# A change to a kernel

A Trainium2 kernel in raw Bass. Each change is traced through the code before it is run; then its result is given, and at the end why.

## The inputs

From the reference program:

~~~python
D_MODEL = 2048
BATCH = 1
SEQ = 512
DEPTH = 1
DEC_BATCH = 1
DEC_SEQ = 32
PAST_LEN = 256
CHUNK = 64
EPS = 1e-6
D_CONV = D_MODEL // 2
CONV_WIDTH = 31
CONV_STATE = CONV_WIDTH - 1
N_HEADS = 8
D_HEAD = 64
D_VHEAD = 2 * D_HEAD
D_ATTN = N_HEADS * D_VHEAD
ROPE_THETA = 10000.0
Q_BLOCK = 128
NEG_INF = -1e30
PEER_HEADS = 8
PEER_NKEYS = 128
PEER_EXPERTS = PEER_NKEYS * PEER_NKEYS
PEER_DKEY = 128
PEER_TOPK = 16
PEER_BLOCK = 128
OFF_GLU_A = 0
OFF_GLU_B = OFF_GLU_A + D_CONV
OFF_Q = OFF_GLU_B + D_CONV
OFF_K = OFF_Q + N_HEADS * 2 * D_HEAD
OFF_V = OFF_K + N_HEADS * 2 * D_HEAD
OFF_GATE_C = OFF_V + D_ATTN
OFF_GATE_A = OFF_GATE_C + D_MODEL
D_IN_PROJ = OFF_GATE_A + D_MODEL
kernel_name = "hybrid_conformer_diffattn_peer_stream_step"
_drawn_inputs = setup_inputs
def setup_inputs(seed: int = 0) -> dict:
    key = jax.random.key(seed)
    ks = jax.random.split(key, 32)
    nrm = jax.random.normal
    f = jnp.float32
    L = DEPTH
    return {
        'x_prompt': nrm(ks[0], (BATCH, SEQ, D_MODEL), f),
        'x_sample': nrm(ks[1], (DEC_BATCH, DEC_SEQ, D_MODEL), f),
        'cache_attn_k': nrm(ks[2], (L, DEC_BATCH, PAST_LEN, N_HEADS, 2, D_HEAD), f),
        'cache_attn_v': nrm(ks[3], (L, DEC_BATCH, PAST_LEN, N_HEADS, D_VHEAD), f),
        'state_conv': nrm(ks[4], (L, DEC_BATCH, CONV_STATE, D_CONV), f) * 0.5,
        'norm1_g': 1.0 + 0.02 * nrm(ks[5], (L, D_MODEL), f),
        'w_in': nrm(ks[6], (L, D_MODEL, D_IN_PROJ), f) * D_MODEL ** -0.5,
        'conv_dw_w': nrm(ks[7], (L, CONV_WIDTH, D_CONV), f) * CONV_WIDTH ** -0.5,
        'conv_dw_b': 0.02 * nrm(ks[8], (L, D_CONV), f),
        'conv_ln_g': 1.0 + 0.02 * nrm(ks[9], (L, D_CONV), f),
        'conv_ln_b': 0.02 * nrm(ks[10], (L, D_CONV), f),
        'w_conv_out': nrm(ks[11], (L, D_CONV, D_MODEL), f) * D_CONV ** -0.5,
        'q_norm_g': 1.0 + 0.02 * nrm(ks[12], (L, D_HEAD), f),
        'k_norm_g': 1.0 + 0.02 * nrm(ks[13], (L, D_HEAD), f),
        'lambda_q1': 0.1 * nrm(ks[14], (L, D_HEAD), f),
        'lambda_k1': 0.1 * nrm(ks[15], (L, D_HEAD), f),
        'lambda_q2': 0.1 * nrm(ks[16], (L, D_HEAD), f),
        'lambda_k2': 0.1 * nrm(ks[17], (L, D_HEAD), f),
        'subln_g': 1.0 + 0.02 * nrm(ks[18], (L, D_VHEAD), f),
        'w_attn_out': nrm(ks[19], (L, D_ATTN, D_MODEL), f) * D_ATTN ** -0.5,
        'w_out': nrm(ks[20], (L, D_MODEL, D_MODEL), f) * D_MODEL ** -0.5,
        'norm2_g': 1.0 + 0.02 * nrm(ks[21], (L, D_MODEL), f),
        'peer_wq': nrm(ks[22], (L, D_MODEL, PEER_HEADS * PEER_DKEY), f) * D_MODEL ** -0.5,
        'peer_k1': nrm(ks[23], (L, PEER_NKEYS, PEER_DKEY // 2), f) * (PEER_DKEY // 2) ** -0.5,
        'peer_k2': nrm(ks[24], (L, PEER_NKEYS, PEER_DKEY // 2), f) * (PEER_DKEY // 2) ** -0.5,
        'peer_u': nrm(ks[25], (L, PEER_EXPERTS, D_MODEL), f) * D_MODEL ** -0.5,
        'peer_v': nrm(ks[26], (L, PEER_EXPERTS, D_MODEL), f) * 0.5,
    }
def setup_inputs(seed=0):
    import zlib
    import numpy as np
    out = dict(_drawn_inputs(seed))
    spreads = {}
    factors = {'conv_ln_g': 7.93,
     'conv_ln_b': 8.538,
     'lambda_q1': 3.953,
     'subln_g': 2.691,
     'q_norm_g': 2.923,
     'k_norm_g': 2.78,
     'norm2_g': 2.754}
    for name, (base, spread) in spreads.items():
        noise = np.random.default_rng([zlib.crc32(name.encode()), seed]).standard_normal(out[name].shape)
        drawn = base * np.exp(spread * noise) if base else spread * noise
        out[name] = __import__('jax').numpy.asarray(drawn.astype(out[name].dtype))
    for name, factor in factors.items():
        out[name] = (out[name] * factor).astype(out[name].dtype)
    return out
~~~

## The kernel

This version passes the check below. Parts that the changes do not touch are left out, as marked.

~~~python
import numpy as np
import concourse.bass as bass
from concourse import mybir
from concourse.alu_op_type import AluOpType as ALU
from contextlib import ExitStack
F32 = mybir.dt.float32
F32R = mybir.dt.float32r
U32 = mybir.dt.uint32
ACT = mybir.ActivationFunctionType
AX = mybir.AxisListType
P = 128
TP, TS = 512, 32
# ... lines 13 to 15 left out
DM = 2048
NH = 8
DH = 64
KD = DM // P
# ... lines 20 to 26 left out
NKEY = 128
UNITW = 2048
NZ, NA, NC_, NO, NQ, NU, NV = 72, 8, 8, 16, 8, 128, 128
# ... lines 30 to 32 left out
U_PU = U_PQ + NQ
U_PV = U_PU + NU
# ... lines 35 to 38 left out
GRP = 8
NGRP = NKEY // GRP
GB = 16
GT = 128
BT = 32
NT = T - GT - BT
A0, B0 = T - GT, NT
BG = P // BT
NGB = NT // GB
SA = NKEY
SB = NKEY // BG
SLOTS = SA + SB
TAIL_DOTS = (2, 2, 2, 2, 2, 1, 1, 1, 1, 1, 1)
V_SLOTS = (8, 12, 12, 12) + (11, 10) * 5 + (11, 0)
NG = 3
# ... lines 54 to 60 left out
C_COS, C_SIN, C_ID, C_BLK, C_PERM, C_ONES, C_NEG, C_END = np.cumsum([0, TP, TP, P, P, P, P, 64]).tolist()
# ... lines 62 to 65 left out
class Count:
    def __init__(self, sem):
        self.sem, self.base, self.n = sem, 0, 0
    def by(self, ins, k=1):
        self.n += k
        return ins.then_inc(self.sem, k)
    def value(self):
        return self.base + self.n
    def loop(self, i, per):
        self.outer, self.per = self.base + self.n, per
        self.base, self.n = i * per + self.outer, 0
# ... lines 77 to 79 left out
def build(nc, w_all, x_t, consts, late, params, lams, keys_t, past_k, past_v, hist,
          y_t, k_t, v_n, cst_p, cst_s):
    ctx = ExitStack()
    with ctx:
# ... lines 84 to 94 left out
        BIG = 2 * KD * T * 4
# ... lines 96 to 168 left out
        gb = au.take("gb", [P, 2, NT])
# ... lines 170 to 172 left out
        w_g = au.take("w_g", [P, SLOTS])
# ... lines 174 to 199 left out
        g_st = aw.take("g_st", [P, 2, NKEY, GB])
# ... lines 201 to 204 left out
        acc = avx.take("acc", [P, KD, T])
        xg_res = Area(X0 + BIG - KD * (T - NT) * 4, KD * (T - NT) * 4).take("xg_res", [P, KD, T - NT])
        b_out = Area(X0 + BIG - KD * (T - NT) * 4, DM * 4).take("b_out", [P, DM])
        rows = [avy.take(f"rows{i}", [P, DM]) for i in range(2)] + [rows2]
        a_st = avy.take("a_st", [P, GRP, NT])
        gl_st = avy.take("gl_st", [P, NGB, GRP, GB])
        wt_hi = [a.take(f"wt_hi{i}", [P, GRP, NT], F32R) for i, a in enumerate((avy, avx))]
        wt_lo = [a.take(f"wt_lo{i}", [P, GRP, NT], F32R) for i, a in enumerate((avy, avx))]
        b_sum = avy.take("b_sum", [P, BT])
        PA = ctx.enter_context(nc.psum_tensor("PA", [P, 4, 512], F32))
        pair = [PA[:, 0:2, :], PA[:, 2:4, :]]
        ST = ctx.enter_context(nc.psum_tensor("ST", [P, 4, 512], F32))
        S, TO = ST[:, 0:2, :], ST[:, 2:4, :]
        h2_g = acc_g = PA[:, :, :].rearrange("p a n -> p (a n)")
        h2_bg = h2_b[:, :, :].rearrange("p a n -> p (a n)")
# ... lines 220 to 225 stand in the diff
        gate_scr = nc.dram_tensor("gate_scr", (2 * KD, P, T), F32, kind="Internal").ap()
        x2_scr = nc.dram_tensor("x2_scr", (KD, P, T), F32, kind="Internal").ap()
        a_scr = nc.dram_tensor("a_scr", (NKEY, P, T), F32, kind="Internal").ap()
        g_scr = nc.dram_tensor("g_scr", (NGB, P, NKEY, GB), F32, kind="Internal").ap()
# ... lines 230 to 232 left out
        v_rows = nc.dram_tensor("v_rows", (NGRP, GRP, P, DM), F32, kind="Internal").ap()
        def sem(name):
            return ctx.enter_context(nc.semaphore(name))
        w_loaded = [sem("w_loaded0"), sem("w_loaded1")]
        hi_ready, lo_ready = sem("hi_ready"), sem("lo_ready")
        lo_part = sem("lo_part")
        unit_done = sem("unit_done")
        tile_done = sem("tile_done")
# ... lines 241 to 263 left out
        ab_full, h2_scaled, h2_rounded = sem("ab_full"), sem("h2_scaled"), sem("h2_rounded")
        a_stored = [sem("a_stored0"), sem("a_stored1")]
        scores_ready, scores_taken, chosen, chosen_t, chosen_taken = (
            sem("scores_ready"), sem("scores_taken"), sem("chosen"), sem("chosen_t"), sem("chosen_taken"))
# ... lines 268 to 275 stand in the diff
        u_loaded, u_turned, u_stored = [sem("u_loaded0"), sem("u_loaded1")], sem("u_turned"), [sem("u_stored0"), sem("u_stored1")]
        c_stored, o_stored, c_loaded = sem("c_stored"), sem("o_stored"), sem("c_loaded")
        o_loaded = sem("o_loaded")
        h2t_ready, h2t_taken, a_g_ready = sem("h2t_ready"), sem("h2t_taken"), sem("a_g_ready")
        acc_g_ready, acc_g_turned, acc_g_added = sem("acc_g_ready"), sem("acc_g_turned"), sem("acc_g_added")
        acc_b_ready, acc_b_turned, b_sum_ready, h2b_spread = sem("acc_b_ready"), sem("acc_b_turned"), sem("b_sum_ready"), sem("h2b_spread")
        def slot(j):
            return j if j < SLOTS else (j - SLOTS + SA) % SLOTS
# ... lines 284 to 290 stand in the diff
        block = ctx.enter_context(nc.Block())
        @block.sync
        def _(sp):
            def load_w(pairno, slot):
                sp.dma_start(raw[:, slot, :], w_all[bass.ds(pairno * 2 + slot, 1)].rearrange("a p n -> p (a n)"))\
                    .then_inc(w_loaded[slot], 16)
            for s in (av_ready, conv_done, cstate_stored, norm_done, v_stored, tr_ready, exp_done, k_stored, sc_ready,
                      o_ready, at_ready, *gate_stored, *a_stored, *g_stored, *x2_stored,
                      *u_stored, c_stored, o_stored):
                sp.sem_inc(s, 1)
            for i in range(4):
                sp.dma_start(xs[:, 4 * i:4 * i + 4, :], x_t[:, 4 * i:4 * i + 4, :]).then_inc(x_loaded[i], 16)
                if i == 1:
                    load_w(0, 0)
            load_w(0, 1)
            def rows_at(v, g0, n):
                cols = DM // GRP
                sp.dma_start(v_rows[bass.ds(v + g0, 1), :, :, n * cols:(n + 1) * cols].rearrange("a c p j -> p (a c) j"),
                             w_all[bass.ds(v * GRP + (g0 * GRP + n + U_PV), 1)].rearrange("a p (c j) -> (a p) c j", c=GRP))\
# ... lines 310 to 317 left out
            def z_loads(hp):
                for r in range(2):
                    h = hp * 2 + r
                    for i in range(ZPH):
                        n = r * ZPH + i
                        sp.wait_ge(lo_ready, hp * (2 * ZPH) + (n + 1))
# ... lines 324 to 376 left out
            def merge_loads(v, gate0, tile0):
                for n in range(2):
                    sp.wait_ge(lo_ready, v * 2 + (n + 1 + NZ + tile0 // 2))
# ... lines 380 to 394 left out
            with sp.Fori(0, NO // 2) as v:
                for n in range(2):
                    for k in range(GRP // 4):
                        rows_at(v, NGRP // 4, n * (GRP // 4) + k)
                    sp.wait_ge(lo_ready, v * 2 + (n + 1 + U_OUT))
# ... lines 400 to 406 left out
            def pq_pu_loads(lo_, hi_, rows=None):
                with sp.Fori(lo_, hi_) as v:
                    for n in range(2):
                        if rows:
                            rows(v, n)
                        sp.wait_ge(lo_ready, v * 2 + (n + 1 + U_PQ))
# ... lines 413 to 420 left out
            for g in range(NGRP // 4):
                b0 = GRP + 4 * g
                pq_pu_loads(b0, b0 + 4, lambda v, n: rows_late(v - b0, 3 * NGRP // 4 + g, n))
            pq_pu_loads(GRP + NGRP, g_end)
            for s in g_stored:
                sp.wait_ge(s, 16 * NGB // 2 + 1)
            for s in a_stored:
# ... lines 428 to 430 left out
            def load_ag(g):
                sp.dma_start(a_st[:, :, :], a_scr[bass.ds(g * GRP, GRP), :, 0:NT].rearrange("c p n -> p c n"))\
                    .then_inc(al_loaded, 16)
                sp.dma_start(gl_st[:, :, :, :].rearrange("p b c n -> p b (c n)"),
                             g_scr[:, :, bass.ds(g * GRP, GRP), :].rearrange("b p c n -> p b (c n)"))\
                    .then_inc(gl_loaded, 16)
            def load_ag_part(n):
                c, b = slice(2 * n, 2 * n + 2), slice(n * NGB // 4, (n + 1) * NGB // 4)
                sp.dma_start(a_st[:, c, :], a_scr[c, :, 0:NT].rearrange("c p n -> p c n")).then_inc(ag0_loaded, 16)
                sp.dma_start(gl_st[:, b, :, :].rearrange("p b c n -> p b (c n)"),
                             g_scr[b, :, 0:GRP, :].rearrange("b p c n -> p b (c n)")).then_inc(ag0_loaded, 16)
            for v in range(g_end, (NQ + NU) // 2):
                for n in range(2):
                    if 2 <= 2 * (v - g_end) + n < 6:
                        load_ag_part(2 * (v - g_end) + n - 2)
                    sp.wait_ge(lo_ready, v * 2 + (n + 1 + U_PQ))
# ... lines 447 to 484 stand in the diff
            pool.memset(u[:, 0:HIST], 0.0).then_inc(u_zeroed, 1)
            def lo_whole(w, slot):
                pool.wait_ge(hi_ready, w + 1)
                pool.tensor_tensor(w_lo[:, slot, :], raw[:, slot, :], w_hi[:, slot, :].bitcast(F32), ALU.subtract)\
                    .then_inc(lo_ready, 1)
            def lo(w, slot, nth):
                pool.wait_ge(hi_ready, w + 1)
                for q in range(4):
                    cols = slice(q * UNITW // 4, (q + 1) * UNITW // 4)
                    ins = pool.tensor_tensor(w_lo[:, slot, cols], raw[:, slot, cols], w_hi[:, slot, cols].bitcast(F32), ALU.subtract)
                    if q < 3:
                        ins.then_inc(lo_part, 1)
                    else:
                        pool.wait_ge(lo_part, nth)
                        ins.then_inc(lo_ready, 1)
# ... lines 500 to 505 left out
            with pool.Fori(1, U_PU // 2 + 1) as v:
# ... lines 507 to 513 left out
            def fetch(j):
                if j >= NG:
                    pool.wait_ge(row_taken, j - NG + 1)
                table = u_rows.rearrange("c b i q n -> (c b i) (q n)") if j < SLOTS else v_rows.rearrange("g c p d -> (g c p) d")
                pool.indirect_dma_start(rows[j % NG][:, :], None, table,
                                        bass.IndirectOffsetOnAxis(v_idx[:, slot(j):slot(j) + 1], 0))\
                    .then_inc(row_loaded[j % NG], 16)
# ... lines 521 to 527 left out
            pool.wait_ge(rows_stored, 16 * NV)
# ... lines 529 to 531 left out
        def _(act):
# ... lines 533 to 536 left out
            act.sem_inc(ab_full, 2)
            def hi(pairno, slot):
                act.wait_ge(w_loaded[slot], pairno * 16 + 16)
                act.activation(w_hi[:, slot, :], raw[:, slot, :], ACT.Copy).then_inc(hi_ready, 1)
# ... lines 541 to 556 left out
            def z_slot(hp, r, i):
# ... lines 558 to 567 left out
                if i in (0, 1):
# ... lines 569 to 572 left out
                    act.activation(xg[:, :], zb[:, j, :], ACT.Copy, scale=par[:, P_QG + i:P_QG + i + 1]).then_inc(z_taken, 1)
# ... lines 574 to 590 left out
            def values_out(h):
# ... lines 592 to 594 left out
                act.activation(v_smp[0:TS, :], TO[0:TS, 1, 0:P], ACT.Copy).then_inc(v_ready, 1)
# ... lines 596 to 604 left out
            def att_at(g, i):
                act.wait_ge(tr_ready, g + 2)
                act.wait_ge(av_ready, g + 1)
                if i < QT:
                    act.activation(a_t[:, 0:(i + 1) * P], TO[:, 0, 0:(i + 1) * P], ACT.Copy).then_inc(at_ready, 1)
                else:
                    own.by(act.activation(a_t[:, 0:2 * TS], TO[:, 0, 0:2 * TS], ACT.Copy))
                    act.activation(a_t[0:TS, 2 * TS:3 * TS], TO[0:TS, 0, 2 * TS:3 * TS], ACT.Copy).then_inc(at_ready, 1)
            def att_o(h, g, i):
# ... lines 614 to 618 left out
                act.activation(oraw[:, i * P:i * P + w], TO[:, 1, 0:w], ACT.Copy).then_inc(o_ready, 1)
# ... lines 620 to 644 left out
            def merge_hi(v, n, unit0):
                act.wait_ge(tile_done, v * 4 + (2 * n + 2 + 2 * unit0))
# ... lines 647 to 676 left out
            for k in range(KD):
                act.wait_ge(h2_scaled, k + 1)
                act.activation(h2_hi[:, k, :], h2_s[:, k, :], ACT.Copy).then_inc(h2_rounded, 1)
# ... lines 680 to 685 left out
            def u_slot(v, n, src):
                m = v * 2 + n
                act.wait_ge(unit_done, m + (1 + NZ + NO + NQ))
                act.wait_ge(a_stored[n], v * 16 + 1)
                act.activation(gb[:, n, :], src[n], ACT.Gelu).then_inc(ab_full, 1)
                hi(v + (U_PU // 2 + 1), n)
                act.wait_ge(ab_full, m + 3)
                act.dma_start(a_scr[bass.ds(m, 1), :, 0:NT].rearrange("a p n -> p (a n)"), gb[:, n, :]).then_inc(a_stored[n], 16)
            for s in range(TT):
# ... lines 695 to 702 left out
                else:
# ... lines 704 to 706 left out
                    act.activation(i2_t[:, t0:t0 + w], S[:, 0, 2 * P:2 * P + w], ACT.Copy).then_inc(chosen_taken, 1)
# ... lines 708 to 722 left out
            for g in range(1, BG):
                act.dma_start(h2_b[g * BT:(g + 1) * BT, :, :], h2_b[0:BT, :, :]).then_inc(h2b_spread, 16)
            u_slot(TT * TOPK_UNITS // 2, 1, PD)
            def gate_copy(v, gq):
# ... lines 727 to 730 left out
                act.activation(g_st[:, b, :, t0:t0 + 4], ST[:, 2 + gq % 2, :].rearrange("p (c t) -> p c t", t=4), ACT.Copy)\
                    .then_inc(grp_taken, 1)
            v0 = U_G0 // 2
            with act.Fori(0, NGB // 2) as v:
                for b in range(2):
                    for i in range(BU):
                        gate_copy(v, 4 * b + i)
                        u_slot(v * BU + (v0 + (BU * b + i) // 2), (BU * b + i) % 2, PD)
# ... lines 739 to 741 left out
                                  g_st[:, b, :, :].rearrange("p c t -> p (c t)")).then_inc(g_stored[b], 16)
            v1 = v0 + NGB * BU // 2
            with act.Fori(0, NU // 2 - v1) as v:
                for n in range(2):
# ... lines 746 to 755 stand in the diff
            own = Count(dve_step)
            def settle():
                dve.wait_ge(dve_step, own.value())
            for s in (zb_full, m_taken, x2_ready, acc_added, grp_taken, u_turned):
# ... lines 760 to 763 left out
            for k in range(KD):
# ... lines 765 to 768 left out
                V.scalar_tensor_tensor(h_lo[:, k, :], xs[:, k, :], par[:, P_G1 + k:P_G1 + k + 1],
                                       h_hi[:, k, :].bitcast(F32), ALU.mult, ALU.subtract).then_inc(xlo_ready, 1)
# ... lines 771 to 773 left out
            V.tensor_reduce(sm[:, S_L:S_L + 2], lam_sb[:, 0:2, :], AX.X, ALU.add).then_inc(lam_ready, 1)
            dve.wait_ge(std_ready, 2)
            own.by(V.reciprocal(rs1[:, :], rs1[:, :]))
            own.by(V.tensor_tensor(sm[:, S_NLAM:S_NLAM + 1], sm[:, S_L + 3:S_L + 4], sm[:, S_L + 2:S_L + 3], ALU.subtract))
# ... lines 778 to 837 left out
            def att_mix(g, i):
# ... lines 839 to 846 left out
                V.scalar_tensor_tensor(e[0:pr, 0, 0:keys], e[0:pr, 1, 0:keys], sm[0:pr, S_C1:S_C1 + 1],
                                       e[0:pr, 0, 0:keys], ALU.mult, ALU.add).then_inc(a_ready, 1)
# ... lines 849 to 875 left out
            def o_norm(h):
# ... lines 877 to 885 left out
                V.scalar_tensor_tensor(o_lo_st[:, :], oraw[:, :], sub,
                                       ohi.bitcast(F32), ALU.mult, ALU.subtract).then_inc(norm_done, 1)
# ... lines 888 to 933 left out
            def att_tile(v, n, k):
                ct = v * 4 + (2 * n + k)
                dve.wait_ge(tile_done, ct + 1)
                dve.wait_ge(gt_loaded[k], v * 32 + (16 * n + 16))
                V.scalar_tensor_tensor(two(m1[:, bass.ds(ct, 1), :].rearrange("p a n -> p (a n)")), two(gt[:, k, :]), 1.0,
                                       PV[k], ALU.add, ALU.mult).then_inc(m_taken, 1)
# ... lines 940 to 958 left out
            with dve.Fori(0, NA // 4) as v:
                own.loop(v, 8)
                for n in range(2):
                    for k in range(2):
# ... lines 963 to 972 left out
                        V.scalar_tensor_tensor(c_lo[:, bass.ds(ct, 1), :].rearrange("p a n -> p (a n)"), ly[:, :], 0.5,
                                               chi.bitcast(F32), ALU.mult, ALU.subtract).then_inc(cn_ready, 1)
                        dve.wait_ge(cn_ready, ct + 1)
            own.endloop(NA // 4)
            with dve.Fori(0, NC_ // 2) as v:
                own.loop(v, 8)
                for n in range(2):
                    for k in range(2):
                        ct = v * 4 + (2 * n + k)
                        dve.wait_ge(tile_done, ct + (KD + 1))
# ... lines 983 to 992 left out
                        V.tensor_tensor(m_lo[:, bass.ds(ct, 1), :].rearrange("p a n -> p (a n)"), ly[:, :], mhi.bitcast(F32),
                                        ALU.subtract).then_inc(merged_ready, 1)
# ... lines 995 to 1037 left out
            def gather_choices(tt):
# ... lines 1039 to 1046 left out
                else:
                    for g in range(BG):
                        V.tensor_copy(v_idx[g * BT:(g + 1) * BT, SA:SLOTS], vf[0:BT, g * SB:(g + 1) * SB]).then_inc(idx_ready, 1)
# ... lines 1050 to 1143 left out
            def split(un, slot):
                dve.wait_ge(hi_ready, un + 1)
                dve.wait_ge(lo_ready, un)
                V.tensor_tensor(w_lo[:, slot, :], raw[:, slot, :], w_hi[:, slot, :].bitcast(F32), ALU.subtract)\
                    .then_inc(lo_ready, 1)
            def dot(v, i, h2_rows=h2_g):
                j = v * DOTS + i
                dve.wait_ge(row_loaded[i % NG], v * (16 * DOTS // NG) + 16 * (i // NG + 1))
                buf = rows[i % NG]
                V.scalar_tensor_tensor(buf[:, :], buf[:, :], 1.0, h2_rows, ALU.mult, ALU.mult,
                                       accum_out=dot_g[:, bass.ds(j, 1)]).then_inc(row_taken, 1)
            def some_dot(v, i):
                dot(v, i, h2_bg if isinstance(v, int) and v * DOTS + i >= SA else h2_g)
            def g_round(v, more):
                def next_hot(gq):
                    if more or gq < 4:
# ... lines 1160 to 1171 left out
                one_hot(0, gq)
            dve.wait_ge(h2t_taken, 16)
            with dve.Fori(0, SA // DOTS) as v:
                g_round(v, True)
# ... lines 1176 to 1228 stand in the diff
            dve.wait_ge(unit_done, NZ + NO + NQ + NU)
            dve.wait_ge(lo_ready, U_PV + 2)
# ... lines 1231 to 1264 stand in the diff
            def hand_over():
                dve.wait_ge(row_taken, 2 * SLOTS)
                V.tensor_copy(rows[0][:, :], acc_g).then_inc(acc_g_ready, 1)
            def take_back():
                dve.wait_ge(acc_g_turned, 1)
# ... lines 1270 to 1281 stand in the diff
            def product(out, slot, w0, ks, rhs_hi, rhs_lo, hooks=None):
                last = None
                n = len(ks)
                for x, k in enumerate(ks):
                    wh = w_hi[:, slot, (w0 + x) * P:(w0 + x + 1) * P]
                    wl = w_lo[:, slot, (w0 + x) * P:(w0 + x + 1) * P]
                    for y, (a, b) in enumerate(((wh, rhs_hi), (wh, rhs_lo), (wl, rhs_hi))):
                        for f in range(2):
                            rhs = (b(k) if callable(b) else b[:, k, :])[:, f * HT:(f + 1) * HT]
                            last = mm(out[:, f, :], a, rhs, start=(x == 0 and y == 0), stop=(x == n - 1 and y == 2))
# ... lines 1292 to 1294 left out
            ident = cst[:, C_ID:C_ID + P]
# ... lines 1296 to 1299 left out
            def spread(out, m, src, start=True, stop=True):
                for f in range(2):
                    last = mm(out[:, f, 0:HT], m, src[:, f * HT:(f + 1) * HT], start=start, stop=stop)
# ... lines 1303 to 1325 left out
            def values(h, j):
# ... lines 1327 to 1330 left out
                nc.tensor.transpose(TO[0:TS, 1, 0:P], zb[:, j, TP:T], ident).then_inc(vt_ready, 1)
# ... lines 1332 to 1380 left out
            def head_hooks(h, r):
                at = {(1, 1): lambda: stats(h, 0), (1, 2): lambda: rot(h, 0),
# ... lines 1383 to 1394 left out
            for hp in range(NH // 2):
                for r in range(2):
                    hooks = head_hooks(hp * 2 + r, r)
                    for i in range(ZPH):
                        n = r * ZPH + i
                        un = hp * (2 * ZPH) + n
                        pe.wait_ge(lo_ready, un + 1)
# ... lines 1402 to 1412 left out
            def merge_unit(v, n, unit0, rhs_hi, rhs_lo, hooks=None):
                pe.wait_ge(lo_ready, v * 2 + (n + 1 + NZ + unit0))
                for k in range(2):
                    pe.wait_ge(m_taken, v * 4 + (2 * n + k + 1 + 2 * unit0))
                    product(PV[k], n, KC * k, range(KC), rhs_hi, rhs_lo, hooks and hooks[k]).then_inc(tile_done, 1)
# ... lines 1418 to 1423 left out
            pe.wait_ge(lo_ready, NZ + 1)
            for ks in (range(KC - 1), range(KC - 1, KC)):
                for t in range(2):
# ... lines 1427 to 1434 left out
                    if ks[0] > 0:
                        last.then_inc(tile_done, 1)
# ... lines 1437 to 1450 left out
            for n in range(2):
                merge_unit(0, n, NA, c_hi, c_lo, ({KC - 2: lambda: pe.wait_ge(cn_ready, KC)}, None) if n == 0 else None)
# ... lines 1453 to 1455 left out
            def out_unit(v, n, hooks=None):
                pe.wait_ge(lo_ready, v * 2 + (n + 1 + U_OUT))
# ... lines 1458 to 1470 left out
            for n in range(2):
                pe.wait_ge(lo_ready, n + 1 + U_PQ)
# ... lines 1473 to 1483 left out
            with pe.Fori(1, NQ // 2) as v:
                for n in range(2):
                    pe.wait_ge(lo_ready, v * 2 + (n + 1 + U_PQ))
# ... lines 1487 to 1490 left out
            def u_unit(v, n, dst, hooks=None):
                pe.wait_ge(lo_ready, v * 2 + (n + 1 + U_PU))
                pe.wait_ge(ab_full, v * 2 + (n + 1))
# ... lines 1494 to 1500 left out
            def h2_turned(part):
                if part == 0:
                    pe.wait_ge(oh_ready, 1)
                else:
                    pe.wait_ge(h2t_taken, 4 * part)
# ... lines 1506 to 1512 left out
            for tt in range(TT):
# ... lines 1514 to 1532 left out
                def gate_sums():
                    pe.wait_ge(chosen_taken, TT - 2)
                    mm(TO[:, 0, 0:NT], late_sb[:, L_BLK16:L_BLK16 + P], e_t[:, 0:NT], start=True, stop=True).then_inc(gsum_ready, 1)
# ... lines 1536 to 1539 left out
            u_unit(TT * TOPK_UNITS // 2, 0, PD, {KD // 2: lambda: h2_turned(0), KD - 1: lambda: h2_turned(1)})
            u_unit(TT * TOPK_UNITS // 2, 1, PD, {KD // 2 + 1: lambda: h2_turned(2), KD - 1: lambda: h2_turned(3)})
            pe.wait_ge(h2t_taken, 16)
            v0 = U_G0 // 2
            with pe.Fori(0, NGB // 2) as v:
                for b in range(2):
                    for i in range(BU):
                        def gates(x, b=b):
# ... lines 1548 to 1552 left out
                            out = ST[:, 2 + gq % 2, :].rearrange("p (c t) -> p c t", t=4)[:, :, t]
                            last = mm(out, oh2[:, sl, :], oh1[:, sl, :], start=True, stop=True)
                            if t == 3:
                                last.then_inc(grp_done, 1)
                        at = {3 * x + 2 - KD * i: (lambda x=x, g=gates: g(x)) for x in range(GB) if 0 <= 3 * x + 2 - KD * i < KD}
                        u_unit(v * BU + (v0 + (BU * b + i) // 2), (BU * b + i) % 2, PD, at)
            v1 = v0 + NGB * BU // 2
# ... lines 1560 to 1595 stand in the diff
    ang = np.arange(TP, dtype=np.float32)[None, :] * np.tile(inv, P // half)[:, None]
    i = np.arange(P)
    blk = (i[:, None] // DH == i[None, :] // DH).astype(np.float32)
    perm = np.zeros((P, P), np.float32)
# ... lines 1600 to 1668 left out
~~~

## The check

Each version is built for the chip and then run in the instruction-level simulator with its race detector on. The run must end, and the outputs must be finite and agree with the reference within bounds. A version can fail by a data race, a semaphore race, a deadlock, NaN or inf, wrong values, a read of memory that it has not written, or a refusal by the build. The simulator fills memory that was never written with NaN and refuses most reads of bytes that still belong to an earlier tile.

## Change 1, to the kernel above

~~~diff
--- before.py
+++ after.py
@@ -220,6 +220,8 @@
         PV = [p[:, :, 0:HT] for p in pair]
         UA = [PA[:, 2 * n, 0:NT] for n in range(2)]
         PD = [ST[:, k, 0:NT] for k in range(2)]
+        PB = [ST[:, 2:4, 0:NT], ST[:, 0:2, 0:NT]]
+        PB_end = [ST[:, 2:4, NT:NT + P], ST[:, 0:2, NT:NT + P]]
         SV, TOV = S[:, :, 0:HT], TO[:, :, 0:HT]
         def two(ap):
             return ap.rearrange("p (a b) -> p a b", a=2)
@@ -268,8 +270,9 @@
         gsum_ready = sem("gsum_ready")
         oh_ready, grp_done, grp_taken = sem("oh_ready"), sem("grp_done"), sem("grp_taken")
         g_stored = [sem("g_stored0"), sem("g_stored1")]
-        xr_loaded, xr_taken, xg_loaded = [sem("xr_loaded0"), sem("xr_loaded1")], sem("xr_taken"), sem("xg_loaded")
+        xr_loaded, xr_taken, xg_loaded = sem("xr_loaded"), sem("xr_taken"), sem("xg_loaded")
         ag0_loaded, al_loaded, gl_loaded, w_prepped = sem("ag0_loaded"), sem("al_loaded"), sem("gl_loaded"), sem("w_prepped")
+        w_multed, w_cast = sem("w_multed"), sem("w_cast")
         acc_added, y_stored = sem("acc_added"), sem("y_stored")
         rows_stored, g_exp, idx_ready = sem("rows_stored"), sem("g_exp"), sem("idx_ready")
         row_loaded, row_taken = [sem(f"row_loaded{i}") for i in range(NG)], sem("row_taken")
@@ -284,7 +287,7 @@
         def slots_at(g, n):
             c, first = V_SLOTS[g], sum(V_SLOTS[:g])
             per = [1 if c else 0] * GRP
-            for x in (0, 2, 1, 7)[:max(c - GRP, 0)]:
+            for x in (0, 7, 1, 6)[:max(c - GRP, 0)]:
                 per[x] += 1
             first += sum(per[:n])
             return list(range(first, first + per[n]))
@@ -447,38 +450,49 @@
                     load_w(v + (U_PQ // 2 + 1), n)
             for s in x2_stored:
                 sp.wait_ge(s, 16 * KD // 2 + 1)
-            sp.wait_ge(w_prepped, GRP)
+            sp.wait_ge(w_prepped, 2)
             for s in a_stored:
                 sp.wait_ge(s, 16 * GRP + 1)
             load_ag(1)
+            def load_unit(g, n):
+                sp.wait_ge(lo_ready, g * GRP + (n + 1 + U_PV))
+                load_w(g * (GRP // 2) + (U_PV // 2 + 1 + n // 2), n % 2)
             for n in range(GRP):
-                sp.wait_ge(lo_ready, n + 1 + U_PV)
-                load_w(U_PV // 2 + 1 + n // 2, n % 2)
-            for s in a_stored:
-                sp.wait_ge(s, 16 * NU // 2 + 1)
-            sp.wait_ge(w_prepped, 2 * GRP)
-            load_ag(2)
+                load_unit(0, n)
+                if n == 5:
+                    for s in a_stored:
+                        sp.wait_ge(s, 16 * NU // 2 + 1)
+                    sp.wait_ge(w_prepped, 4)
+                    load_ag(2)
             with sp.Fori(1, NGRP - 2) as g:
                 for n in range(GRP):
-                    sp.wait_ge(lo_ready, g * GRP + (n + 1 + U_PV))
-                    load_w(g * (GRP // 2) + (U_PV // 2 + 1 + n // 2), n % 2)
-                sp.wait_ge(w_prepped, g * GRP + 2 * GRP)
-                load_ag(g + 2)
-            sp.wait_ge(acc_b_turned, 1)
+                    load_unit(g, n)
+                    if n == 5:
+                        sp.wait_ge(w_prepped, g * 2 + 4)
+                        load_ag(g + 2)
+            def load_x2(n):
+                sp.dma_start(gb[:, :, :], x2_scr[2 * n:2 * n + 2, :, 0:NT].rearrange("a p n -> p a n")).then_inc(xr_loaded, 16)
+            def store_y(d0, d1):
+                sp.wait_ge(acc_added, 2 + (NGRP - 1) * GRP + (d1 + 1) // 2 + d1 // KD)
+                sp.dma_start(y_t[d0:d1].rearrange("a p n -> p a n"), acc[:, d0:d1, :]).then_inc(y_stored, 16)
+            load_x2(0)
+            sp.wait_ge(acc_b_turned, 2)
             sp.dma_start(xg_res[:, :, :], x2_scr[:, :, NT:T].rearrange("c p n -> p c n")).then_inc(xg_loaded, 16)
-            for n in range(2 * GRP - 2):
-                sp.wait_ge(lo_ready, (NGRP - 2) * GRP + n + 1 + U_PV)
-                load_w((NGRP - 2) * (GRP // 2) + U_PV // 2 + 1 + n // 2, n % 2)
-                for d in (2 * n, 2 * n + 1):
-                    if d < KD:
-                        if d >= 2:
-                            sp.wait_ge(xr_taken, d - 1)
-                        sp.dma_start(gb[:, d % 2, :], x2_scr[d, :, 0:NT]).then_inc(xr_loaded[d % 2], 16)
-            sp.wait_ge(acc_g_added, 2)
-            for d in range(KD):
-                sp.wait_ge(acc_added, 2 + (NGRP - 1) * KD + d + 1)
-                sp.dma_start(y_t[d], acc[:, d, :]).then_inc(y_stored, 16)
-            sp.wait_ge(y_stored, 16 * KD)
+            for n in range(GRP):
+                load_unit(NGRP - 2, n)
+            for n in range(GRP):
+                if n < GRP - 2:
+                    load_unit(NGRP - 1, n)
+                if n:
+                    sp.wait_ge(xr_taken, n)
+                    load_x2(n)
+                if n == 3:
+                    sp.wait_ge(acc_g_added, 2)
+                if n >= 3:
+                    store_y(2 * (n - 3), 2 * (n - 2))
+            for d0, d1 in ((10, 12), (12, 14), (14, 15), (15, 16)):
+                store_y(d0, d1)
+            sp.wait_ge(y_stored, 16 * (GRP + 1))
             sp.wait_ge(k_stored, 16 * NH + 1)
         @block.gpsimd
         def _(pool):
@@ -746,10 +760,19 @@
                     u_slot(v + v1, n, PD)
             act.wait_ge(row_taken, SLOTS)
             act.activation(a_el[:, :], dot_g[:, :], ACT.Gelu).then_inc(a_g_ready, 1)
-            with act.Fori(0, NV // 2 - 1) as v:
-                for n in range(2):
-                    act.wait_ge(tile_done, v * 4 + (2 * n + 2 + 4 * NA))
-                    hi(v + (U_PV // 2 + 1), n)
+            def v_halves(g, b, more, his):
+                for n in range(his):
+                    act.wait_ge(tile_done, g * KD + (2 * n + 2 + 4 * NA))
+                    hi(g * (GRP // 2) + (U_PV // 2 + 1 + n // 2), n % 2)
+                    if more and n in (3, 4):
+                        c = slice(4 * (n - 3), 4 * (n - 2))
+                        act.wait_ge(w_multed, g * 2 + (n - 2))
+                        act.activation(wt_hi[1 - b][:, c, :], a_st[:, c, :], ACT.Copy).then_inc(w_cast, 1)
+            with act.Fori(0, NGRP // 2 - 1) as v:
+                for b in range(2):
+                    v_halves(v * 2 + b, b, True, GRP)
+            v_halves(NGRP - 2, 0, True, GRP)
+            v_halves(NGRP - 1, 1, False, GRP - 2)
         @block.vector
         def _(dve):
             V = nc.vector
@@ -1176,53 +1199,67 @@
             dve.wait_ge(h2b_spread, 16 * (BG - 1))
             for v in range(SA // DOTS, NGB // 2):
                 g_round(v, v < NGB // 2 - 1)
-            def prep(parity, c):
-                a = a_st[:, c, :]
-                own.by(V.tensor_tensor(a.rearrange("p (b n) -> p b n", n=GB), a.rearrange("p (b n) -> p b n", n=GB),
-                                       gl_st[:, :, c, :], ALU.mult))
-                settle()
-                own.by(V.tensor_copy(wt_hi[parity][:, c, :], a))
-                settle()
-                V.tensor_tensor(wt_lo[parity][:, c, :], a, wt_hi[parity][:, c, :].bitcast(F32), ALU.subtract).then_inc(w_prepped, 1)
+            def weigh(h):
+                c = slice(4 * h, 4 * h + 4)
+                a = a_st[:, c, :].rearrange("p c (b n) -> p c b n", n=GB)
+                return V.tensor_tensor(a, a, gl_st[:, :, c, :].rearrange("p b c n -> p c b n"), ALU.mult)
+            def weighed_lo(parity, h):
+                c = slice(4 * h, 4 * h + 4)
+                V.tensor_tensor(wt_lo[parity][:, c, :], a_st[:, c, :], wt_hi[parity][:, c, :].bitcast(F32), ALU.subtract)\
+                    .then_inc(w_prepped, 1)
             i = 0
             for w in range(U_PV - 13, U_PV + 1):
                 split(w, w % 2)
                 for _ in range(TAIL_DOTS[w - U_PV + 13] if w < U_PV - 2 else 0):
                     some_dot(NGB // 2, i)
                     i += 1
-                if w >= U_PV - 2:
-                    if w == U_PV - 2:
-                        dve.wait_ge(ag0_loaded, 128)
-                    for c in (range(0, 3), range(3, 6), range(6, GRP))[w - U_PV + 2]:
-                        prep(0, c)
+                if w == U_PV - 2:
+                    dve.wait_ge(ag0_loaded, 128)
+                    for h in range(2):
+                        own.by(weigh(h))
+                    settle()
+                if w == U_PV - 1:
+                    for h in range(2):
+                        own.by(V.tensor_copy(wt_hi[0][:, 4 * h:4 * h + 4, :], a_st[:, 4 * h:4 * h + 4, :]))
+                    settle()
+                if w == U_PV:
+                    for h in range(2):
+                        weighed_lo(0, h)
             assert NGB // 2 * DOTS + i == SLOTS
             split(U_PV + 1, 1)
-            def add(q, d, k, first):
-                dve.wait_ge(tile_done, q + (2 * KD + 1))
+            def add(q, n, first, k=None):
+                d = slice(2 * n, 2 * n + 2) if k is None else slice(2 * n + k, 2 * n + k + 1)
+                part = PB[n % 2] if k is None else PB[n % 2][:, k:k + 1, :]
+                dve.wait_ge(tile_done, q * 2 + (4 * NA + (2 if k is None else k + 1)))
                 if first:
-                    V.tensor_copy(acc[:, d, 0:NT], PD[k]).then_inc(acc_added, 1)
+                    V.tensor_copy(acc[:, d, 0:NT], part).then_inc(acc_added, 1)
                 else:
-                    V.tensor_tensor(acc[:, d, 0:NT], PD[k], acc[:, d, 0:NT], ALU.add).then_inc(acc_added, 1)
-            def residual(d):
-                dve.wait_ge(xr_loaded[d % 2], 16 * (d // 2 + 1))
-                dve.wait_ge(acc_added, (NGRP - 2) * KD + (d + 3))
-                V.tensor_tensor(acc[:, d, 0:NT], gb[:, d % 2, :], acc[:, d, 0:NT], ALU.add).then_inc(xr_taken, 1)
+                    V.tensor_tensor(acc[:, d, 0:NT], part, acc[:, d, 0:NT], ALU.add).then_inc(acc_added, 1)
+            def residual(n):
+                dve.wait_ge(xr_loaded, 16 * (n + 1))
+                dve.wait_ge(acc_added, (NGRP - 2) * GRP + (n + 3))
+                V.tensor_tensor(acc[:, 2 * n:2 * n + 2, 0:NT], gb[:, :, :], acc[:, 2 * n:2 * n + 2, 0:NT], ALU.add)\
+                    .then_inc(xr_taken, 1)
             def gather_add(x, v):
                 j = SLOTS + x
                 dve.wait_ge(row_loaded[j % NG], v * (16 * LOOP_SLOTS // NG) + 16 * (j // NG + 1))
                 dve.wait_ge(row_taken, v * LOOP_SLOTS + j)
                 col = slot(j) if x < SB else v * LOOP_SLOTS + slot(j)
-                V.scalar_tensor_tensor(acc_g, rows[j % NG][:, :], w_g[:, bass.ds(col, 1)], acc_g, ALU.mult, ALU.add)\
-                    .then_inc(row_taken, 1)
+                if x in (0, SB):
+                    V.tensor_scalar(acc_g, rows[j % NG][:, :], w_g[:, bass.ds(col, 1)], None, ALU.mult).then_inc(row_taken, 1)
+                else:
+                    V.scalar_tensor_tensor(acc_g, rows[j % NG][:, :], w_g[:, bass.ds(col, 1)], acc_g, ALU.mult, ALU.add)\
+                        .then_inc(row_taken, 1)
             def b_handed():
                 dve.wait_ge(row_taken, SLOTS + SB)
                 V.tensor_copy(b_out[:, :], acc_g).then_inc(acc_b_ready, 1)
                 dve.wait_ge(acc_b_ready, 1)
-                own.by(V.memset(acc_g, 0.0))
-                settle()
+            def b_back(n):
+                dve.wait_ge(acc_b_turned, n % 2 + 1)
+                V.tensor_copy(acc[:, 8 * (n % 2):8 * (n % 2) + 8, B0:A0].rearrange("p (a b) n -> p a b n", b=4),
+                              PB_end[n % 2].rearrange("p a (b n) -> p a b n", n=BT))
             ident_v = cst[:, C_ID:C_ID + P]
             dve.wait_ge(row_taken, SLOTS)
-            own.by(V.memset(acc_g, 0.0))
             dve.wait_ge(a_g_ready, 1)
             own.by(V.tensor_tensor(w_g[:, :], gate_g[:, :], a_el[:, :], ALU.mult))
             settle()
@@ -1231,34 +1268,43 @@
             def group(g, g0, v, more, splits, pre=None, first=False, last=False):
                 parity = g0 % 2
                 for n in range(GRP):
-                    for k in range(2):
-                        q = g * KD + (2 * n + k)
-                        dve.wait_ge(acc_added, q + 1)
-                        add(q, 2 * n + k, k, first)
-                        if k == 0 and more and 3 <= n < 7:
-                            if n == 3:
-                                dve.wait_ge(al_loaded, g * 16 + 16)
-                                dve.wait_ge(gl_loaded, g * 16 + 16)
-                            prep(1 - parity, 2 * (n - 3))
-                            prep(1 - parity, 2 * (n - 3) + 1)
+                    q = g * GRP + n
+                    dve.wait_ge(acc_added, q + 1)
+                    if last:
+                        dve.wait_ge(xr_taken, n + 1)
                     if pre and n in pre:
                         pre[n]()
-                    for s in slots_at(g0, n):
+                    if last and n == GRP - 1:
+                        add(q, n, first, 0)
+                        add(q, n, first, 1)
+                    else:
+                        add(q, n, first)
+                    here = slots_at(g0, n)
+                    for s in here[:1]:
                         gather_add(s, v)
                     if n < splits:
                         split(g * GRP + (n + U_PV + 2), n % 2)
-                    if last:
-                        residual(2 * n)
-                        residual(2 * n + 1)
+                    if more and n == 2:
+                        dve.wait_ge(al_loaded, g * 16 + 16)
+                        dve.wait_ge(gl_loaded, g * 16 + 16)
+                    if more and n in (2, 3):
+                        weigh(n - 2).then_inc(w_multed, 1)
+                    if more and n in (4, 5):
+                        dve.wait_ge(w_cast, g * 2 + (n - 3))
+                        weighed_lo(1 - parity, n - 4)
+                    for s in here[1:]:
+                        gather_add(s, v)
+                    if last and n < GRP - 1:
+                        residual(n + 1)
             own.by(V.tensor_tensor(b_sum[:, :], ident_v[:, 0:BT], ident_v[:, BT:2 * BT], ALU.add))
             settle()
             own.by(V.tensor_tensor(b_sum[:, :], b_sum[:, :], ident_v[:, 2 * BT:3 * BT], ALU.add))
             settle()
             V.tensor_tensor(b_sum[:, :], b_sum[:, :], ident_v[:, 3 * BT:4 * BT], ALU.add).then_inc(b_sum_ready, 1)
             for g in range(4):
-                group(g, g, 0, True, GRP, {0: b_handed} if g == 3 else None, first=(g == 0))
+                group(g, g, 0, True, GRP, {0: b_handed, 2: lambda: b_back(2), 3: lambda: b_back(3)} if g == 3 else None, first=(g == 0))
             with dve.Fori(0, (NGRP - 6) // 2) as v:
-                own.loop(v, 4 * GRP)
+                own.loop(v, 0)
                 for b in range(2):
                     group(v * 2 + (b + 4), b + 4, v, True, GRP)
             own.endloop((NGRP - 6) // 2)
@@ -1270,12 +1316,11 @@
                 dve.wait_ge(xg_loaded, 16)
                 V.tensor_tensor(acc[:, :, A0:T], PA[:, :, :].rearrange("p a (b n) -> p (a b) n", n=GT), xg_res[:, :, BT:T - NT], ALU.add)\
                     .then_inc(acc_g_added, 1)
-                V.tensor_tensor(acc[:, :, B0:A0], ST[:, 2, :].rearrange("p (b n) -> p b n", n=BT), xg_res[:, :, 0:BT], ALU.add)\
-                    .then_inc(acc_g_added, 1)
-            group(NGRP - 2, NGRP - 2, 0, True, GRP, None, last=True)
+                V.tensor_tensor(acc[:, :, B0:A0], acc[:, :, B0:A0], xg_res[:, :, 0:BT], ALU.add).then_inc(acc_g_added, 1)
+            group(NGRP - 2, NGRP - 2, 0, True, GRP)
             hand_over()
-            dve.wait_ge(xr_taken, KD)
-            group(NGRP - 1, NGRP - 1, 0, False, GRP - 2, {0: take_back})
+            residual(0)
+            group(NGRP - 1, NGRP - 1, 0, False, GRP - 2, {2: take_back}, last=True)
         @block.tensor
         def _(pe):
             mm = nc.tensor.matmul
@@ -1560,36 +1605,41 @@
             with pe.Fori(0, NU // 2 - v1) as v:
                 for n in range(2):
                     u_unit(v + v1, n, PD)
-            pe.wait_ge(ab_full, 2 + NU)
-            def v_group(g, b):
-                pe.wait_ge(w_prepped, g * GRP + GRP)
+            def v_group(g, b, at=None):
+                pe.wait_ge(w_prepped, g * 2 + 2)
                 for n in range(GRP):
                     pe.wait_ge(lo_ready, g * GRP + (n + 1 + U_PV))
+                    pe.wait_ge(acc_added, g * GRP + (n + 1))
+                    if at and n in at:
+                        at[n]()
                     for k in range(2):
-                        pe.wait_ge(acc_added, g * KD + (2 * n + k + 1))
                         last = None
                         for c in range(GRP):
                             o = (c * 2 + k) * P
                             wh, wl = w_hi[:, n % 2, o:o + P], w_lo[:, n % 2, o:o + P]
                             for y, (a, r_) in enumerate(((wh, wt_hi), (wh, wt_lo), (wl, wt_hi))):
-                                last = mm(PD[k], a, r_[b][:, c, :], start=(c == 0 and y == 0), stop=(c == GRP - 1 and y == 2))
+                                last = mm(PB[n % 2][:, k, :], a, r_[b][:, c, :], start=(c == 0 and y == 0), stop=(c == GRP - 1 and y == 2))
                         last.then_inc(tile_done, 1)
-            for g in range(4):
-                v_group(g, g % 2)
-            pe.wait_ge(acc_b_ready, 1)
-            pe.wait_ge(b_sum_ready, 1)
-            for d in range(KD):
-                last = mm(ST[:, 2, d * BT:(d + 1) * BT], b_out[:, d * P:(d + 1) * P], b_sum[:, :], start=True, stop=True)
-            last.then_inc(acc_b_turned, 1)
+            def b_turn(n):
+                pe.wait_ge(acc_b_ready, 1)
+                pe.wait_ge(b_sum_ready, 1)
+                for d in range(8):
+                    last = mm(PB_end[n % 2][:, d // 4, d % 4 * BT:(d % 4 + 1) * BT],
+                              b_out[:, (8 * (n % 2) + d) * P:(8 * (n % 2) + d + 1) * P], b_sum[:, :], start=True, stop=True)
+                last.then_inc(acc_b_turned, 1)
+            def acc_g_turn():
+                pe.wait_ge(acc_g_ready, 1)
+                for d in range(KD):
+                    last = nc.tensor.transpose(PA[:, d // 4, (d % 4) * GT:(d % 4 + 1) * GT], rows[0][:, d * P:(d + 1) * P], ident)
+                last.then_inc(acc_g_turned, 1)
+            v_group(0, 0, {1: lambda: pe.wait_ge(ab_full, 2 + NU)})
+            for g in range(1, 4):
+                v_group(g, g % 2, {n: lambda n=n: b_turn(n) for n in (2, 3)} if g == 3 else None)
             with pe.Fori(2, NGRP // 2 - 1) as v:
                 for b in range(2):
                     v_group(v * 2 + b, b)
             v_group(NGRP - 2, 0)
-            pe.wait_ge(acc_g_ready, 1)
-            for d in range(KD):
-                last = nc.tensor.transpose(PA[:, d // 4, (d % 4) * GT:(d % 4 + 1) * GT], rows[0][:, d * P:(d + 1) * P], ident)
-            last.then_inc(acc_g_turned, 1)
-            v_group(NGRP - 1, 1)
+            v_group(NGRP - 1, 1, {1: acc_g_turn})
 def _constants():
     half = DH // 2
     inv = (10000.0 ** (-np.arange(half, dtype=np.float32) / half)).astype(np.float32)
~~~

### Trace

1. The hunks in order.
 - PB (ST banks 2:4, then 0:2, columns 0:384) and PB_end (same banks, columns 384:512) are added.
 - xr_loaded becomes one semaphore; w_multed and w_cast are new.
 - Extra gather slots go to units 0, 7, 1, 6.
 - SP: load_ag moves to n == 5; load_x2 and store_y work on pairs; y_stored ends at 16*9.
 - ACT: v_halves adds the wt_hi casts.
 - DVE: weigh/weighed_lo replace prep; add and residual take two tiles; memsets of acc_g become tensor_scalar; b_back is new.
 - take_back reads acc B0:A0 instead of ST[:, 2, :].
 - PE: v_group writes PB; b_turn writes PB_end inside group 3; acc_g_turn runs at unit 1 of the last group; the ab_full wait moves to unit 1.

2. Semaphore scale of the product pipeline. T = 544, NT = 384, KD = 16, GRP = 8, NGRP = 16. The old final wait `2 + (NGRP - 1) * KD + d + 1` shows acc_added starts at 2. Unit q now waits for q+1, which means adds 0..q-2 are done. So PB[q%2] was read by add q-2 before unit q rewrites it. The DVE wait `q * 2 + (4 * NA + 2)` gives 34 for unit 0 and 288 for q = 127; the old `q + 33` at the second tile of each gives the same. This closes.

3. First use of PB[0], banks ST 2 and 3. Can ACT still be copying gates there? u_unit 127 waits ab_full 128, so with the initial 2 the Gelu of unit 125 is done. Those tail Gelus follow every gate_copy on ACT's FIFO. Banks 0 and 1 hold the last PD values, and unit 1 waits `ab_full, 2 + NU` first through `at[1]`, ahead of its matmuls. Both close.

4. Weights. Group 0: weigh, settle, copy, settle, two weighed_lo; w_prepped = 2, matching v_group(0). Within group g, DVE weighs halves at n = 2, 3 (w_multed 2g+1, 2g+2). ACT casts after hi at n = 3, 4. DVE waits w_cast 2g+1, 2g+2 at n = 4, 5. wt_hi[1-b] was last read in group g-1, and ACT has waited for a tile of group g. For g = 0, SP loads unit slots 0..5 and then waits w_prepped 4. DVE's split at n = 5 needs only load 5, already issued, and ACT's casts need nothing later. No cycle. g = 7 gives 18 and g = 13 gives 30, then load_ag(15); these match.

5. Gathers. Slots sum to 8 + 36 + 105 + 11 = 160. Group 3 starts at slot 32 = SB, so b_handed at n = 0 precedes x = 32. It waits row_taken 192, copies acc_g, and waits acc_b_ready before tensor_scalar overwrites all of PA. x = 0 writes acc_g before anything reads it. The new tensor_scalar takes SBUF in and a [P,1] scalar, with fp32 PSUM out, which VectorE may write. Closed.

6. b_turn against its neighbours. In group 3, unit n = 2, PE runs:
 `pe.wait_ge(acc_added, g * GRP + (n + 1))` = 27, then `at[n]()`, which is b_turn(2). Eight matmuls fill PB_end[0] = ST[:, 2:4, 384:512], and the last increments acc_b_turned to 1. Directly after, with no wait, PE issues `last = mm(PB[n % 2][:, k, :], ...)`. For k = 0 this writes ST bank 2 columns 0:384, and for k = 1 bank 3. Columns are disjoint, but the banks are the same.

7. Who reads PB_end[0], and when? DVE in group 3, n = 2: wait acc_added 27, then `pre[2]()` = b_back(2), whose wait is `acc_b_turned` 1. It copies ST[:, 2:4, 384:512]. Only afterwards does `add(q, n, first)` wait tile_done for unit 26. So is the copy ordered against unit 26's own matmuls? acc_b_turned is raised before those matmuls. PE's next relevant wait is acc_added 28 for unit 27, and unit 27 is in the other pair. Nothing holds PE until b_back is finished, and nothing holds b_back until unit 26 is finished. The fact that b_back precedes add(26) protects only unit 28 (wait 29).

8. b_turn(3)/b_back(3) repeats this on ST banks 0:2: acc_b_turned 2 releases DVE while PE starts unit 27 on the same two banks. The gathers in front do not repair the order, since DVE's position is not a semaphore for PE. The Trainium skill's PSUM page says a TensorE write and a VectorE read on one bank and quadrant collide even at disjoint columns, and that the guard must be by bank × quadrant. All 128 partitions are used, so quadrants do not separate them. The old code kept this result in ST[:, 2, :] while products used banks 0 and 1, so it had no such overlap. This suspicion stays open as a fault.

9. Start flags: every b_turn matmul has start=True, but no accumulation group is open in its bank, since unit n-2 is complete. Clearing the bits of old columns does not change data. Values therefore survive if the accesses do not overlap in time.

10. Tail. residual(0) runs after group 14; residual(n+1) runs after add n of group 15, and each add waits xr_taken n+1. load_x2(n) waits xr_taken n, so gb is free. DVE's take_back at n = 2 needs acc_g_turned, given by PE at unit 1 after acc_g_ready. store_y starts after acc_g_added 2. Its waits are 123 for d1 = 2, 130 for d1 = 15 and 131 for d1 = 16, matching the split add of unit 7. Stores: five plus four = 9 = GRP + 1. xg_res overwrites b_out after acc_b_turned 2. In that last add, DVE reads bank 0 while PE may write bank 1 of the pair, so the banks differ. Closed.

11. take_back reads acc[:, :, B0:A0] written by b_back in group 3. Many later DVE increments are waited for by DVE itself between them, such as acc_added, so the write is complete.

12. Weighing: counts, loads, casts and tail stores agree. The remaining fault is in group 3: b_back's reads of ST banks 2:4 and then 0:2 are unordered with the unit matmuls issued just after b_turn. It needs no unusual schedule, because PE goes straight on while DVE is released. The forecast is a PSUM bank conflict; the doubt is whether the detector judges disjoint columns by bank.

Verdict before the run: it fails with a data race (chance of passing: 30 in 100).

### Result

The version failed with a data race.

~~~text
PsumBankConflict: PSUM bank conflict (core 0): DVE READ(ST) and the earlier PE WRITE(ST) both use PSUM bank 6, partitions 0-31, and nothing orders them: the earlier instruction is PE instruction #19270 and engine DVE is only synchronized with PE instructions through #19246.
Prior Instruction I-23326 :  PE Matmult out=[dt.float32@ST_set+1024:[[2048, 128], [1, 384]]] in=[dt.float32r@wt_hi1_141_set+2688:[[3072, 128], [1, 384]], dt.float32r@w_lo_51_set+1792:[[4096, 128], [1, 128]]] start_tensor_calc=False stop_tensor_calc=True tile_size=(128, 128) tile_position=(0, 0)  update:S[tile_done]++1
Current Instruction I-9305 : DVE TensorCopy wait:S[acc_b_turned]>=1 out=[dt.float32@acc_133_set+384:[[8704, 128], [544, 8], [1, 32]]] in=[dt.float32@ST_set+1408:[[2048, 128], [512, 2], [1, 128]]] 
~~~

## Trying a fix

Step 7 found this. The reader is b_back(2), released by `acc_b_turned` 1 and reading from ST+1408; the writer is unit 26's last k = 0 matmul at ST+1024, reported bank 6. Both b_back calls need their unit's second `tile_done`; the following add already orders later writes.

~~~diff
--- before.py
+++ after.py
@@ -1257,4 +1257,5 @@
             def b_back(n):
                 dve.wait_ge(acc_b_turned, n % 2 + 1)
+                dve.wait_ge(tile_done, (3 * GRP + n) * 2 + (4 * NA + 2))
                 V.tensor_copy(acc[:, 8 * (n % 2):8 * (n % 2) + 8, B0:A0].rearrange("p (a b) n -> p a b n", b=4),
                               PB_end[n % 2].rearrange("p a (b n) -> p a b n", n=BT))
~~~

The waits become 86 for unit 26 and 88 for unit 27, so both banks of each pair are finished before b_back reads. PE reuses the pairs at units 28 and 29 only after add 26 and add 27, which follow b_back on DVE. No deadlock arises, since each add already needs the same count. The remaining risk is that the copy has no increment of its own, or that a later fault in the tail was hidden. Chance of passing: 85 in 100.

The patched version passed the check.

The run confirms that the two `tile_done` waits, 86 and 88, remove the conflict, and that no later fault in the tail was hidden from the check; the patched version was not run on a chip. The patch cures the fault. It gives up the overlap of each `b_back` copy with its own unit's matmuls. The other place to mend is PE, waiting for a semaphore that `b_back` raises before the unit's matmuls.

## Why change 1 failed

The rule is that a TensorE write and a VectorE read must be ordered by PSUM bank × quadrant, even where their columns are disjoint. It comes from the message's "nothing orders them" and from the Trainium skill's PSUM page. Before the change, this result lay in ST bank 2 while the products used banks 0 and 1.

A chip would be harmed if the accesses overlap: that page measures errors and wrong reads even at disjoint columns (this kernel on a chip: not run).

The trace in hindsight. The trace's forecast was right. Steps 6 and 7 decided it: "directly after, with no wait", PE writes the banks that `b_back` reads, and `add` waits for unit 26 only afterwards. The message settles the doubt left in step 12, since the checker judges by bank. Step 8's second pair, `b_back(3)` against the matmuls of unit 27 on ST banks 0 and 1, is the same fault at n = 3; the message does not name it, and the patched version orders it too.

Step 1 is loose: "load_x2 and store_y work on pairs", but of the nine stores, seven are pairs and two are single tiles, (14, 15) and (15, 16). Step 3 rests partly on left-out lines (`U_G0`, `BU`).

To carry over. When a side result moves into unused columns of a PSUM bank that a matmul stream also writes, check that its VectorE read is ordered against the matmuls issued after it is ready, by bank and quadrant; the semaphore raised by its own producer does not cover them.
